# A change to a kernel

A Trainium2 kernel in Tile. Each change is traced through the code before it is run; then its result is given, and at the end why.

## The inputs

From the reference program:

~~~python
D_MODEL = 1024
BATCH = 1
SEQ = 512
DEPTH = 2
DA_HEADS = 4
DA_QK_DIM = 64
DA_V_DIM = 2 * DA_QK_DIM
DA_QK_WIDTH = DA_HEADS * 2 * DA_QK_DIM
DA_WIDTH = DA_HEADS * DA_V_DIM
ROPE_THETA = 500000.0
ROT_DIM = DA_QK_DIM // 4
Q_BLOCK = 128
HG_HEADS = 4
HG_K_DIM = 128
HG_V_DIM = 128
HG_K_WIDTH = HG_HEADS * HG_K_DIM
HG_V_WIDTH = HG_HEADS * HG_V_DIM
HG_CHUNK = 64
FFN_HIDDEN = -(-8 * D_MODEL // (3 * 256)) * 256
NORM_EPS = 1e-6
IN_SIZES = (DA_QK_WIDTH, DA_QK_WIDTH, DA_WIDTH,
            HG_K_WIDTH, HG_K_WIDTH, HG_K_WIDTH, HG_V_WIDTH, HG_V_WIDTH,
            D_MODEL, D_MODEL)
IN_WIDTH = sum(IN_SIZES)
DEPTH_2 = 1
N_Q_HEADS = 8
N_KV_HEADS = 2
HEAD_DIM = 64
Q_GROUP = N_Q_HEADS // N_KV_HEADS
ATTN_WIDTH = N_Q_HEADS * HEAD_DIM
KV_WIDTH = N_KV_HEADS * HEAD_DIM
WINDOW = 128
BLOCK = 128
N_BUCKETS = 32
MAX_DISTANCE = 128
NEG_INF = -1e30
SSM_WIDTH = D_MODEL // 2
SSM_GROUP = 16
SSM_GROUPS = SSM_WIDTH // SSM_GROUP
SSM_STATE = 64
DT_MIN = 1e-3
def setup_inputs(seed=0):
    out = dict(first_inputs(seed))
    for name, value in second_inputs(seed + 1).items():
        if name != "x":
            out[name + "_2"] = value
    return out
def setup_inputs(seed=0):
    import zlib
    import numpy as np
    out = dict(_drawn_inputs(seed))
    spreads = {}
    factors = {'da_norm': 3.727,
     'hg_norm': 6.02,
     'ffn_norm': 2.699,
     'sinks_2': 8.0,
     'lam_re_2': 64.0,
     'b_re_2': 3.062,
     'b_im_2': 3.071,
     'c_re_2': 3.086,
     'c_im_2': 3.091}
    for name, (base, spread) in spreads.items():
        noise = np.random.default_rng([zlib.crc32(name.encode()), seed]).standard_normal(out[name].shape)
        drawn = base * np.exp(spread * noise) if base else spread * noise
        out[name] = __import__('jax').numpy.asarray(drawn.astype(out[name].dtype))
    for name, factor in factors.items():
        out[name] = (out[name] * factor).astype(out[name].dtype)
    return out
~~~

## The kernel

This version passes the check below. Parts that the changes do not touch are left out, as marked.

~~~python
from contextlib import ExitStack
from itertools import chain
import math
import numpy as np
import concourse.bass as bass
import concourse.tile as tile
from concourse import mybir
from concourse._compat import with_exitstack
F32 = mybir.dt.float32
F32R = mybir.dt.float32r
I32 = mybir.dt.int32
U8 = mybir.dt.uint8
AF = mybir.ActivationFunctionType
ALU = mybir.AluOpType
AX = mybir.AxisListType
PSUM = bass.MemoryType.PSUM
D = 1024
S = 512
FH = 2816
EPS = 1e-6
# ... lines 21 to 58 left out
def model_kernel(ctx: ExitStack, tc: tile.TileContext, I, O, dbg=None):
    nc = tc.nc
    V, A, P, PE = nc.vector, nc.scalar, nc.gpsimd, nc.tensor
    def pool(stack, name, bufs=1, **kw):
# ... lines 63 to 69 left out
    xgp = pool(ctx, "xg")
# ... lines 71 to 78 left out
    def mm_ps():
        return mmp.tile([128, 512], F32, name="mm", tag="mm", bufs=3)
    def at_ps():
        return atp.tile([128, 512], F32, name="at", tag="at", bufs=2)
# ... lines 83 to 90 left out
    def mark(label):
        if dbg is not None and "_marks" in dbg:
            dbg["_marks"].append((label, int(nc.cur_bb.bb.instructions[-1].name.split("-")[1])))
    def dump(name, ap):
        if dbg is not None and name in dbg:
# ... lines 96 to 98 left out
    P.dma_start(out=prow0, in_=I["attn_norm"][0].rearrange("(a b) -> a b", b=128))
    A.dma_start(out=ident, in_=I["ident"])
# ... lines 101 to 107 left out
    V.tensor_scalar(out=ones, in0=ident, scalar1=0.0, scalar2=1.0, op0=ALU.mult, op1=ALU.add)
# ... lines 109 to 113 left out
    V.memset(eps2[:, 0:4], EPS * EPS)
    V.memset(eps2[:, 4:8], EPS)
# ... lines 116 to 122 left out
    def load_params(t0):
        nc.sync.dma_start(out=cf, in_=I["cf"])
        r0 = 0
        for name, n in PARAM_ROWS:
            ap = I[name]
# ... lines 128 to 131 left out
        da = I["da_lambda"]
        nc.sync.dma_start(out=lamt, in_=bass.AP(da.tensor, da.offset, [[0, 128], [64, 8], [1, 64]]))
        cmt = []
        for a, n, tag in ((0, 4, "hKT"), (4, 3, "hW1")):
            t = t0.tile([128, n, 128], I32, name=tag, tag=tag, bufs=1)
            nc.sync.dma_start(out=t, in_=I["cm"][:, a * 128:(a + n) * 128].rearrange("p (a b) -> p a b", b=128))
# ... lines 138 to 140 left out
    xg = xgp.tile([128, 8, 2, S], F32R, name="xg")
# ... lines 142 to 148 left out
    def x_store(m, src=None):
        A.dma_start(out=xd[:, m, :], in_=cur["x"][:, m, :] if src is None else src)
    def xs(k):
        return xg[:, k, 0, :], xg[:, k, 1, :]
    def col(name, i):
        return pcol[:, rows[name] + i:rows[name] + i + 1]
    def wsplit(raw, keep=None):
        n = raw.shape[1]
        p, nb = (wp, 6) if keep is None else (keep, 8)
        hi = p.tile([128, 512], F32R, name="whi", tag="whi", bufs=nb)
        lo = p.tile([128, 512], F32R, name="wlo", tag="wlo", bufs=nb)
        A.activation(out=hi[:, :n], in_=raw, func=AF.Copy)
        V.tensor_tensor(out=lo[:, :n], in0=raw, in1=hi[:, :n], op=ALU.subtract)
        return hi[:, :n], lo[:, :n]
    class WChunk:
        def __init__(self, W, k0, kn, c0, cn, loader=None, keep=None):
            self.raw = wp.tile([128, 1024], F32, name="wraw", tag="wraw", bufs=4)
            rv = self.raw[:, :kn * cn].rearrange("p (k c) -> p k c", c=cn)
            if loader is None:
                nc.sync.dma_start(out=rv, in_=W[k0 * 128:(k0 + kn) * 128, c0:c0 + cn].rearrange("(k p) c -> p k c", p=128))
            else:
                loader(rv)
            self.cn, self.n, self.parts, self.keep = cn, kn * cn, {}, keep
        def __call__(self, k, m):
            o = k * self.cn
            q = o // 512
            if q not in self.parts:
                self.parts[q] = wsplit(self.raw[:, q * 512:min(q * 512 + 512, self.n)], self.keep)
            o += m.start - q * 512
            return tuple(t[:, o:o + m.stop - m.start] for t in self.parts[q])
    def mm3(ps, ah, al, bh, bl, first, last):
        PE.matmul(out=ps, lhsT=ah, rhs=bh, start=first, stop=False)
        PE.matmul(out=ps, lhsT=ah, rhs=bl, start=False, stop=False)
        PE.matmul(out=ps, lhsT=al, rhs=bh, start=False, stop=last)
    def stack_split(src, dst):
        keys = dst.shape[1] == 4
        for c in range(2):
            own, other = slice(c * 64, c * 64 + 64), slice(64 - c * 64, 128 - c * 64)
            A.activation(out=dst[own, c, :], in_=src[own, :], func=AF.Copy)
            if keys:
                A.activation(out=dst[other, c, :], in_=src[own, :], func=AF.Copy)
                P.memset(dst[other, 2 + c, :].bitcast(F32), 0.0)
            V.tensor_tensor(out=dst[own, 2 + c, :] if keys else dst[other, c, :], in0=src[own, :], in1=dst[own, c, :],
                            op=ALU.subtract)
    def mm_stacked(pss, q, k):
        for c in range(2):
            PE.matmul(out=pss[c], lhsT=q[:, c, :], rhs=k[:, c, :], start=True, stop=False)
            PE.matmul(out=pss[c], lhsT=q[:, c, :], rhs=k[:, 2 + c, :], start=False, stop=True)
    def projA(W, c0, nm, xsf, K=8, kbase=0, loader=None, hooks=None):
        pss = [mm_ps() for _ in range(nm)]
        kc = 8 // nm
        for k0 in range(0, K, kc):
            kn = min(kc, K - k0)
            w = WChunk(W, kbase + k0, kn, c0, 128 * nm, loader and (lambda rv: loader(rv, k0, kn)))
            for ka in range(0, kn, 4 // nm):
                for m in range(nm):
                    for k in range(ka, min(kn, ka + 4 // nm)):
                        xh, xl = xsf(k0 + k)
                        wh, wl = w(k, slice(m * 128, (m + 1) * 128))
                        mm3(pss[m], wh, wl, xh, xl, k0 + k == 0, k0 + k == K - 1)
            if hooks is not None:
                next(hooks, None)
        return pss
    def projA3(specs, xsf, hooks=None):
        banks = [mm_ps(), mm_ps(), mm_ps(), at_ps(), at_ps(), hg_ps()]
        pss = [banks[0:2], [banks[2], banks[5]], banks[3:5]]
        for k0 in (0, 4):
            for (W, c0), ps in zip(specs, pss):
                w = WChunk(W, k0, 4, c0, 256)
                for ka in (0, 2):
                    for m in range(2):
                        for k in (ka, ka + 1):
                            xh, xl = xsf(k0 + k)
                            wh, wl = w(k, slice(m * 128, (m + 1) * 128))
                            mm3(ps[m], wh, wl, xh, xl, k0 + k == 0, k0 + k == 7)
                if hooks is not None:
                    next(hooks, None)
        return pss
    def rstd_cols(cps):
        n = cps.shape[1]
        c = stile([128, 4], "rc")[:, :n]
        V.tensor_scalar(out=c, in0=cps, scalar1=EPS, scalar2=None, op0=ALU.add)
        r = stile([128, 4], "rr")[:, :n]
        P.tensor_tensor(out=r, in0=c, in1=mhalf[:, :n], op=ALU.pow)
        return r
    def bcast_cols(r, tag="bc"):
# ... lines 235 to 239 left out
        bc = stile([128, 512], tag, bufs=1)[:, :n * 128]
        A.copy(out=bc, in_=bp)
        return bc
# ... lines 243 to 252 left out
    class Norm:
# ... lines 254 to 256 left out
        def on(self, m, x):
            sc = {} if self.pre is None else {"scale": self.pre[:, m:m + 1]}
# ... lines 259 to 265 left out
        def finish(self):
            self.cols = rstd_cols(sum_cols([self.ss], inv1024))
            yield
            self.bc = bcast_cols(self.cols)
            yield
    def split_gain(m, x, g):
        A.activation(out=xg[:, m, 0, :], in_=x, func=AF.Copy, scale=g)
        V.scalar_tensor_tensor(out=xg[:, m, 1, :], in0=x, scalar=g, in1=xg[:, m, 0, :], op0=ALU.mult, op1=ALU.subtract)
    class FirstNorm:
        def start(self, ah, va, vb, Win):
            self.xt = [ah.tile([128, 4, 512], F32, name="H4", tag="H4", bufs=2) for _ in range(2)]
            self.xm = [va[:, m, :] for m in range(4)] + [vb[:, m, :] for m in range(4)]
            self.ah, pre = ah, {}
            for q in range(4):
                nc.sync.dma_start(out=self.xt[q // 2][:, :, q % 2 * 256:q % 2 * 256 + 256],
                                  in_=I["x"][0, :, q * 256:q * 256 + 256].rearrange("(t p) c -> p t c", p=128))
                if q % 2 == 0:
                    pre[q] = WChunk(Win, q, 2, 1024, 512)
# ... lines 284 to 287 left out
            for _ in range(WARM):
# ... lines 289 to 292 left out
            for m in range(4):
                self.tile(m)
                if m % 2:
                    pre[0](m // 2, slice(0, 512))
            return pre
        def tile(self, m):
# ... lines 299 to 302 left out
            A.activation(out=xg[:, m, 0, :], in_=tp, func=AF.Copy, scale=g)
            V.scalar_tensor_tensor(out=xg[:, m, 1, :], in0=tp, scalar=g, in1=xg[:, m, 0, :],
# ... lines 305 to 308 left out
        def finish(self):
# ... lines 310 to 321 left out
            V.tensor_scalar(out=self.ms, in0=self.ms, scalar1=1.0 / 1024, scalar2=EPS, op0=ALU.mult, op1=ALU.add)
# ... lines 323 to 325 left out
            self.bc = bcast_cols(self.cols)
# ... lines 327 to 330 left out
        V.tensor_scalar(out=tmp, in0=ang, scalar1=1.0 / TWO_PI, scalar2=0.25 * shift, op0=ALU.mult, op1=ALU.add)
        V.tensor_scalar(out=tmp, in0=tmp, scalar1=MAGIC, scalar2=None, op0=ALU.add)
        V.tensor_scalar(out=tmp, in0=tmp, scalar1=-MAGIC, scalar2=None, op0=ALU.add)
        V.scalar_tensor_tensor(out=out, in0=tmp, scalar=-CW[0], in1=ang, op0=ALU.mult, op1=ALU.add)
        V.scalar_tensor_tensor(out=out, in0=tmp, scalar=-CW[1], in1=out, op0=ALU.mult, op1=ALU.add)
        V.scalar_tensor_tensor(out=out, in0=tmp, scalar=-CW[2], in1=out, op0=ALU.mult, op1=ALU.add)
        if shift:
            V.tensor_scalar(out=out, in0=out, scalar1=math.pi / 2, scalar2=None, op0=ALU.add)
        V.tensor_scalar(out=out, in0=out, scalar1=PI_LO, scalar2=-PI_LO, op0=ALU.min, op1=ALU.max)
# ... lines 340 to 346 left out
    def rope_tables(t0, ropeC, ropeS):
# ... lines 348 to 350 left out
        nc.sync.dma_start(out=pi, in_=I["positions"].to_broadcast([128, 512]))
        pf = t()
        V.tensor_copy(out=pf, in_=pi)
        V.tensor_scalar(out=pf, in0=pf, scalar1=fcol, scalar2=None, op0=ALU.mult)
# ... lines 355 to 357 left out
        V.tensor_scalar(out=ropeS, in0=ropeS, scalar1=sgn, scalar2=None, op0=ALU.mult)
        A.dma_start(out=roped[:, 0, :], in_=ropeC)
        A.dma_start(out=roped[:, 1, :], in_=ropeS)
    def small_tables(t0, lamt, cmt):
# ... lines 362 to 364 left out
        V.tensor_tensor(out=lpr, in0=lamt[:, 0::2, :], in1=lamt[:, 1::2, :], op=ALU.mult)
        lsum = stile([128, 4], "lsum", bufs=1)
        V.tensor_reduce(out=lsum, in_=lpr, axis=AX.X, op=ALU.add)
        P.tensor_tensor(out=lsum, in0=ecol[:, 0:4], in1=lsum, op=ALU.pow)
        V.tensor_tensor(out=fg, in0=pcol[:, rows["final_norm"]:rows["final_norm"] + 8],
                        in1=pcol[:, rows["norm_mix_pre_2"]:rows["norm_mix_pre_2"] + 8], op=ALU.mult)
        fn = pcol[:, rows["final_norm"]:rows["final_norm"] + 8]
        V.tensor_tensor(out=fgs, in0=fn, in1=fn, op=ALU.mult)
        V.tensor_scalar(out=fgs, in0=fgs, scalar1=EPS, scalar2=None, op0=ALU.add)
        half = stile([128, 8], "half", bufs=1)
        V.memset(half, 0.5)
        P.tensor_tensor(out=fgs, in0=fgs, in1=half, op=ALU.pow)
# ... lines 377 to 389 left out
        V.tensor_tensor(out=mx, in0=lg[:, :, 0, :], in1=lg[:, :, 1, :], op=ALU.max)
# ... lines 391 to 393 left out
        P.tensor_tensor(out=ex.rearrange("p a b c -> p (a b c)"), in0=ecol[:, 0:16],
                        in1=ex.rearrange("p a b c -> p (a b c)"), op=ALU.pow)
        yield
        den = sp.tile([128, 2, 4], F32, name="den")
        V.tensor_tensor(out=den, in0=ex[:, 0], in1=ex[:, 1], op=ALU.add)
        V.reciprocal(out=den, in_=den)
        for l in range(2):
            V.tensor_tensor(out=ex[:, l], in0=ex[:, l], in1=den, op=ALU.mult)
        V.tensor_tensor(out=lbc[:, 0], in0=ex[:, 0], in1=ex[:, 1], op=ALU.add)
        V.tensor_tensor(out=lbc[:, 0], in0=lbc[:, 0], in1=ex[:, 0], op=ALU.subtract)
        V.tensor_scalar(out=lbc[:, 1], in0=lbc[:, 0], scalar1=-1.0, scalar2=1.0, op0=ALU.mult, op1=ALU.add)
        yield
    def bias_table(sp):
        rb = stile([32, 8], "rb", bufs=1)
        P.dma_start(out=rb, in_=I["rel_bias_2"])
# ... lines 409 to 411 left out
        R = sp.tile([8, 384], F32, name="R")
        V.memset(R, NEG)
        V.tensor_copy(out=R[:, 128:256], in_=vp[0:8, 0:128])
        P.dma_start(out=Rd, in_=R)
        P.dma_start(out=Rx, in_=Rd.unsqueeze(1).to_broadcast([8, 128, 384]))
    def hl_split(src, dst):
        A.activation(out=dst[:, 0, :], in_=src, func=AF.Copy)
        V.tensor_tensor(out=dst[:, 1, :], in0=src, in1=dst[:, 0, :], op=ALU.subtract)
    def head_norm(out, gain, extra=None):
        ssq = stile([128, 4], "hss")
        for t in range(4):
            jk = stile([128, 128], "hjk")
            A.activation(out=jk, in_=out[:, t * 128:(t + 1) * 128], func=AF.Square, accum_out=ssq[:, t:t + 1])
        yield
        V.tensor_scalar(out=ssq, in0=ssq, scalar1=1.0 / 128, scalar2=EPS, op0=ALU.mult, op1=ALU.add)
        r = stile([128, 4], "rr")
        P.tensor_tensor(out=r, in0=ssq, in1=mhalf[:, 0:4], op=ALU.pow)
        yield
        ov = out.rearrange("p (a b) -> p a b", b=128)
        V.tensor_tensor(out=ov, in0=ov, in1=r.unsqueeze(2).to_broadcast([128, 4, 128]), op=ALU.mult)
# ... lines 432 to 435 left out
        if extra is None:
            A.activation(out=out, in_=tp, func=AF.Copy, scale=gain)
        else:
            V.scalar_tensor_tensor(out=out, in0=tp, scalar=gain, in1=extra, op0=ALU.mult, op1=ALU.mult)
        yield
    def gate(Wg, c0, p, tag, bufs, hooks=None):
        out = []
        for ps in projA(Wg, c0, 2, xs, hooks=hooks):
# ... lines 444 to 448 left out
    def gated(o, W, gA, loader=None, extra=iter(())):
        for mq in range(4):
            ya = projA(W, mq * 256, 2, lambda k: (o[:, k, 0, :], o[:, k, 1, :]), K=4,
                       loader=loader and (lambda rv, k0, kn: loader(rv, mq)))
            for j in range(2):
                g = gA[mq * 2 + j]
                V.tensor_tensor(out=g, in0=ya[j], in1=g, op=ALU.mult)
            next(extra, None)
    def gated_add(o, W, gA, gB, mrg, extra=iter(())):
        for mq in range(4):
            yb = projA(W, mq * 256, 2, lambda k: (o[:, k, 0, :], o[:, k, 1, :]), K=4)
            gb = gB(mq)
            for j in range(2):
                V.tensor_tensor(out=gb[j], in0=yb[j], in1=gb[j], op=ALU.mult)
                V.tensor_tensor(out=gb[j], in0=gb[j], in1=gA[mq * 2 + j], op=ALU.add)
                hl_split(gb[j], mrg[:, mq * 2 + j])
            next(extra, None)
    def attn_layer(l, nrm, xstack, setup=None):
        Win = I["w_in"][l]
        with ExitStack() as mst:
            with ExitStack() as st:
# ... lines 470 to 472 left out
                with ExitStack() as s2:
                    last = heads(l, Win, nrm, oA, oB, op_, pool(s2, "ah"))
                mp = pool(st, "mg")
                extra = iter(()) if setup is None else setup(mp)
                mark("gateA")
                gA = []
                for mq in range(4):
                    gA += gate(Win, 4096 + mq * 256, mp, "gA", 8, last)
                mark("w_a")
                oAs = mp.tile([128, 4, 2, 512], F32R, name="oAs", tag="oS")
                for h in range(4):
                    hl_split(oA[:, h, :], oAs[:, h])
                gated(oAs, I["w_a"][l], gA, extra=extra)
                mark("gateB")
                gB = []
                for mq in range(2):
                    gB.append(gate(Win, 5120 + mq * 256, mp, "gB", 4))
                    next(extra, None)
                mark("w_b")
                mrg = right_tile(mst, "mrg", [128, 8, 2, 512], F32R)
                oBs = mp.tile([128, 4, 2, 512], F32R, name="oBs", tag="oS")
                for h in range(4):
                    hl_split(oB[:, h, :], oBs[:, h])
                def gb(mq):
                    if mq < 2:
                        gB.append(gate(Win, 5120 + (mq + 2) * 256, mp, "gB", 4))
                    return gB[mq]
                gated_add(oBs, I["w_b"][l], gA, gb, mrg, extra)
                dump(f"oA{l}", oA)
                dump(f"oB{l}", oB)
            mark("w_o")
# ... lines 504 to 506 left out
            for mq in range(4):
                pss = projA(I["w_o"][l], mq * 256, 2, lambda k: (mrg[:, k, 0, :], mrg[:, k, 1, :]))
                for j in range(2):
                    m = mq * 2 + j
                    V.tensor_tensor(out=xT[:, m, :], in0=pss[j], in1=xT[:, m, :], op=ALU.add)
# ... lines 512 to 515 left out
    def heads(l, Win, nrm, oA, oB, op_, ah):
# ... lines 517 to 520 left out
        def projV(c0, dst, hooks=None, pre={}):
            banks = [mm_ps(), mm_ps(), mm_ps(), at_ps()]
            for k0 in range(0, 8, 2):
                w = pre.get(k0) or WChunk(Win, k0, 2, c0, 512)
                for k in range(2):
                    xh, xl = xs(k0 + k)
                    wh, wl = w(k, slice(0, 512))
                    for t in range(4):
                        ts_ = slice(t * 128, (t + 1) * 128)
                        mm3(banks[t], xh[:, ts_], xl[:, ts_], wh, wl, k0 + k == 0, k0 + k == 7)
                if hooks is not None:
                    next(hooks, None)
            rcol = nrm.cols
            for t in range(4):
                A.activation(out=dst[:, t, :], in_=banks[t], func=AF.Copy, scale=rcol[:, t:t + 1])
        def proj_rope(c0, tag):
            mark("proj_" + tag)
            ps = projA(Win, c0, 1, xs)[0]
# ... lines 539 to 544 left out
            dst = ah.tile([128, 2 if tag == "aq" else 4, 512], F32R, name=tag, tag=tag, bufs=2)
            stack_split(t1, dst)
            return dst
# ... lines 548 to 551 left out
        def proj_h(h, rest=None):
            mark(f"projH{h}")
# ... lines 554 to 572 left out
            ks = ah.tile([128, 512], F32, name="hks", tag="hks", bufs=1)
            V.tensor_tensor(out=ks, in0=H4[:, 0, :], in1=H4[:, 3, :], op=ALU.add)
            if rest is not None:
                rest()
                mark(f"projH{h}")
            dps = hg_ps()
            for b in range(4):
                sl = slice(b * 128, (b + 1) * 128)
                PE.matmul(out=dps[:, sl], lhsT=ks[:, sl], rhs=q[:, sl], start=True, stop=True)
# ... lines 582 to 588 left out
        def attn(h, q, k):
            o = mi_ps()
            for i in range(4):
                mark(f"attn{h}")
# ... lines 593 to 595 left out
                qs = slice(i * 128, (i + 1) * 128)
                pss = [at_ps(), at_ps()]
                mm_stacked(pss, q[:, :, qs], k)
                for c in range(2):
                    ps = pss[c]
                    V.tensor_reduce(out=mx[:, c:c + 1], in_=ps, axis=AX.X, op=ALU.max)
# ... lines 602 to 617 left out
                mark(f"attn{h}")
# ... lines 619 to 626 left out
        def hgrn(h, H4, F2, Wd, sg, KT):
# ... lines 628 to 630 left out
            for li, hh in enumerate(LEVELS + [128]):
                nb = 512 // (2 * hh)
                mark(f"hgrn{h}")
                if hh <= 64:
# ... lines 635 to 638 left out
                    for b in range(4):
                        sl = slice(b * 128, (b + 1) * 128)
# ... lines 641 to 644 left out
                else:
                    ps = hg_ps()
                    for b in range(4):
                        sl, tl = slice(b * 128, (b + 1) * 128), slice((b ^ 1) * 128, (b ^ 1) * 128 + 128)
# ... lines 649 to 652 left out
                for half in range(2):
                    v = H4[:, 2 * half:2 * half + 2, :].rearrange("p d (n two h) -> p d n two h", two=2, h=hh)
                    tgt = v[:, :, :, half, :]
                    mul = Tv[:, :, :, 1 - half]
                    if hh == 128 and half == 0:
                        for d in range(2):
                            for n in range(nb):
                                A.activation(out=tgt[:, d, n, :], in_=tgt[:, d, n, :], func=AF.Copy,
                                             scale=mul[:, d, n:n + 1])
                    elif hh == 1:
                        V.tensor_tensor(out=tgt.rearrange("p d n h -> p d (n h)"),
                                        in0=tgt.rearrange("p d n h -> p d (n h)"), in1=mul, op=ALU.mult)
                    else:
                        V.tensor_tensor(out=tgt, in0=tgt, in1=mul.unsqueeze(3).to_broadcast([128, 2, nb, hh]),
# ... lines 667 to 672 left out
            mark(f"hgrn{h}")
            vs = slice(h * 128, (h + 1) * 128)
            ps = hg_ps()
            for b in range(4):
                sl = slice(b * 128, (b + 1) * 128)
# ... lines 678 to 681 left out
            mark(f"hgrn{h}")
# ... lines 683 to 689 left out
            mark(f"hgrn{h}")
            o = hg_ps()
            for t in range(4):
                tl = slice(t * 128, (t + 1) * 128)
# ... lines 694 to 702 left out
        def both(*gens):
            gens = list(gens)
            while gens:
                for g in list(gens):
                    n = 2 if getattr(g, "__name__", "") == "hgrn" else 1
                    for _ in range(n):
# ... lines 709 to 711 left out
        mark("projV")
        hooks = nrm.finish()
        projV(1024, va, hooks, nrm.start(ah, va, vb, Win) if l == 0 else {})
        if l == 0:
            raw = load_params(ah)
            rope_tables(ah, Crs, Srs)
            small_tables(ah, *raw)
        mark("projV")
        projV(3072, vb, hooks)
        rbc = cur["rbc"] = nrm.bc
# ... lines 722 to 736 left out
    def ffn_layer(l, nrm, on_x, extra=None):
        xT = cur["x"]
        with ExitStack() as st:
# ... lines 740 to 742 left out
            acts = {}
            def up(j, pg=None, pu=None):
                mark("up")
                pg = pg or projA(I["w_gate"][l], j * 128, 2, xs)
# ... lines 747 to 752 left out
                pu = pu or projA(I["w_up"][l], j * 128, 2, xs)
                for i in range(2):
                    V.tensor_tensor(out=ss[i], in0=pu[i], in1=ss[i], op=ALU.mult)
                    a = fp.tile([128, 2, 512], F32R, name="a", tag="a", bufs=12)
                    hl_split(ss[i], a)
                    acts[j + i] = a
            def down(g, last):
                mark("down")
                g0, n = groups[g]
                for mq in range(4):
                    pss = projA(I["w_down"][l], mq * 256, 2, lambda k: (acts[g0 + k][:, 0, :], acts[g0 + k][:, 1, :]),
                                K=n, kbase=g0)
                    for i in range(2):
                        m = mq * 2 + i
                        t = fp.tile([128, 512], F32, name="dt", tag="dt", bufs=2)
                        V.tensor_tensor(out=t, in0=pss[i], in1=rbc, op=ALU.mult)
                        V.tensor_tensor(out=xT[:, m, :], in0=xT[:, m, :], in1=t, op=ALU.add)
                        if last:
                            on_x(m, xT[:, m, :])
            first = projA3([(I["w_gate"][l], 0), (I["w_up"][l], 0), (I["w_gate"][l], 256)], xs,
                           nrm.finish())
            rbc = nrm.bc
            for j in range(0, 22, 2):
                if j == 0:
                    up(j, first[0], first[1])
                elif j == 2:
                    up(j, first[2])
# ... lines 780 to 785 left out
                mark("extra")
                next(extra, None)
            for _ in extra:
# ... lines 789 to 797 left out
    def mul(o, a, b, eng=V):
        eng.tensor_tensor(out=o, in0=a, in1=b, op=ALU.mult)
    def sub(o, a, b, eng=V):
        eng.tensor_tensor(out=o, in0=a, in1=b, op=ALU.subtract)
    def add(o, a, b, eng=V):
        eng.tensor_tensor(out=o, in0=a, in1=b, op=ALU.add)
    def cmul(dr, di, ar, ai, br, bi, tmp, eng=V):
        mul(dr, ar, br, eng)
        mul(tmp, ai, bi, eng)
        sub(dr, dr, tmp, eng)
        mul(di, ar, bi, eng)
        mul(tmp, ai, br, eng)
# ... lines 810 to 812 left out
    def s5_setup(sp):
        fr, fi, abr, abi, e4c, e4s = (s5c[:, j, :] for j in range(6))
        raw = sp.tile([16, 3, 128], F32, name="praw")
        for j, nm in enumerate(("lam_re_2", "lam_im_2")):
            ap = I[nm]
            A.dma_start(out=raw[:, j, :], in_=bass.AP(ap.tensor, ap.offset, [[128, 16], [1, 128]]))
        ld = sp.tile([16, 2], F32, name="pld")
        ap = I["log_dt_2"]
        A.dma_start(out=ld, in_=bass.AP(ap.tensor, ap.offset, [[2, 16], [1, 2]]))
        P.tensor_tensor(out=ld, in0=ecol[0:16, 0:2], in1=ld, op=ALU.pow)
        yield
        V.tensor_copy(out=raw[:, 2, :].rearrange("p (a b) -> p a b", b=64),
# ... lines 825 to 827 left out
        for j in range(3):
            PE.transpose(tp[:, j * 16:(j + 1) * 16], raw[:, j, :], ident[0:16, 0:16])
        pp = sp.tile([128, 12, 16], F32, name="pp")
        V.tensor_copy(out=pp[:, 0:3, :], in_=tp[:, 0:48].rearrange("p (a b) -> p a b", b=16))
        lr, li, dt, th, mag, ct, sn, nr, den, t0, t1, t2 = (pp[:, j, :] for j in range(12))
        mul(th, li, dt)
        mul(t0, lr, dt)
# ... lines 835 to 838 left out
        mul(abr, mag, ct)
        mul(abi, mag, sn)
        V.tensor_scalar(out=nr, in0=abr, scalar1=-1.0, scalar2=None, op0=ALU.add)
        mul(den, lr, lr)
        mul(t0, li, li)
        add(den, den, t0)
        V.reciprocal(out=den, in_=den)
        mul(fr, nr, lr)
        mul(t0, abi, li)
        add(fr, fr, t0)
        mul(fr, fr, den)
        mul(fi, abi, lr)
        mul(t0, nr, li)
        sub(fi, fi, t0)
        mul(fi, fi, den)
        mul(mg4, mag, mag)
        mul(mg4, mg4, mg4)
        cc, ss_ = ct, sn
        for o1, o2 in ((t1, t2), (e4c, e4s)):
            mul(o1, cc, cc)
            mul(t0, ss_, ss_)
            sub(o1, o1, t0)
            mul(o2, cc, ss_)
# ... lines 862 to 865 left out
    def s5_params(sp, tiles):
        dsk = sp.tile([32, 16], F32, name="dsk")
        ap = I["d_skip_2"]
# ... lines 869 to 876 left out
        for i in tiles:
            bb = sp.tile([128, 2, 4, 16], F32, name="bb", tag="bb", bufs=1)
            for j, nm in enumerate(("b_re_2", "b_im_2")):
                ap = I[nm]
# ... lines 881 to 895 left out
            R = sp.tile([128, 2, 4, NC_], F32, name="Rt", tag="Rt", bufs=1)
# ... lines 897 to 903 left out
            while n < NC_:
# ... lines 905 to 907 left out
                if n < NC_:
                    mul(ec[:, 2, :], ec[:, 0, :], ec[:, 0, :], P)
                    mul(ec[:, 3, :], ec[:, 1, :], ec[:, 1, :], P)
                    mul(ec[:, 4, :], ec[:, 0, :], ec[:, 1, :], P)
# ... lines 912 to 915 left out
            for j, nm in enumerate(("c_re_2", "c_im_2")):
                ap = I[nm]
# ... lines 918 to 959 left out
    for l in range(2):
        with ExitStack() as xstack:
# ... lines 962 to 973 left out
            with ExitStack() as st:
                st.enter_context(tc.manual_schedule(engines={mybir.EngineType.Pool}))
                sp = pool(st, "s5p")
                extra = s5_params(sp, (2 * l, 2 * l + 1))
                ffn_layer(l, nrm, on_x, chain(lower_bounds(sp), extra) if l == 0 else extra)
            if l == 0:
                nrm1 = n1
            else:
# ... lines 982 to 999 left out
                Win = I["w_in_2"][0]
                first = projA3([(Win, 512), (Win, 768), (Win, 1024)], xs, both_norms())
# ... lines 1002 to 1004 left out
    def local_attention(lp, oL, kvp):
# ... lines 1006 to 1011 left out
        si = I["sinks_2"]
# ... lines 1013 to 1018 left out
        mark("kv")
        pad(lp, 992)
        kt = lp.tile([128, 512], F32, name="kt", tag="kt", bufs=1)
        V.tensor_tensor(out=kt, in0=kvp[0], in1=rbc, op=ALU.mult)
# ... lines 1023 to 1025 left out
        V.tensor_tensor(out=vt, in0=kvp[1], in1=rbc, op=ALU.mult)
# ... lines 1027 to 1032 left out
        mark("q2")
# ... lines 1034 to 1040 left out
        mark("local")
        for n in range(4):
# ... lines 1043 to 1045 left out
            for i0 in (0, 2):
                pvs = [at_ps().rearrange("p (a b) -> p a b", b=256) for _ in range(2)]
                qsl = slice(n * 128, (n + 1) * 128)
                ksl = slice((n - 1) * 128 + j0, (n + 1) * 128)
                for i in range(2):
                    mm_stacked([pvs[kv][:, i, j0:] for kv in range(2)], qs[i0 + i][:, :, qsl], kh[:, :, ksl])
                for kv in range(2):
# ... lines 1053 to 1057 left out
                    V.tensor_reduce(out=mx, in_=lg[:, :, j0:], axis=AX.X, op=ALU.max)
# ... lines 1059 to 1084 left out
    def s5(sp, U4, z):
        for i in range(4):
# ... lines 1087 to 1092 left out
            R = sp.tile([128, 2, 4, NC_], F32, name="R", tag="R", bufs=2)
            A.dma_start(out=R, in_=Rtd[:, :, 4 * i:4 * i + 4, :])
            ma = sp.tile([128, 4, NC_], F32, name="ma", tag="ma", bufs=1)
            A.copy(out=ma, in_=mg4[:, 4 * i:4 * i + 4].unsqueeze(2).to_broadcast([128, 4, NC_]))
            P.memset(ma[:, :, 0:1], 0.0)
            px = [at_ps(), at_ps()]
            for s in range(4):
                for ri in range(2):
                    PE.matmul(out=px[ri][:, s * NC_:(s + 1) * NC_], lhsT=BT[:, s, ri, :], rhs=U4[:, 4 * i + s, :],
                              start=True, stop=True)
            Rc, Rs = (R[:, j].rearrange("p s n -> p (s n)") for j in range(2))
            def big(tag, bufs=1):
                return sp.tile([128, 512], F32, name=tag, tag=tag, bufs=bufs)
            xr, xi, tq, tq2 = big("xr"), big("xi"), big("tq"), big("tq2")
            mul(xr, px[0], Rc)
            mul(tq, px[1], Rs)
            add(xr, xr, tq)
            mul(xi, px[1], Rc)
            mul(tq2, px[0], Rs)
            sub(xi, xi, tq2)
            mav = ma.rearrange("p s n -> p (s n)")
            for t in (xr, xi):
                V.tensor_tensor_scan(out=t, data0=mav, data1=t, initial=0.0, op0=ALU.mult, op1=ALU.add)
# ... lines 1116 to 1125 stand in the diff
            for s in range(4):
                PE.matmul(out=py[:, s * NC_:(s + 1) * NC_], lhsT=T[:, s, :], rhs=U4[:, 4 * i + s, :], start=True, stop=False)
                for ri, hs in enumerate((hr, hi)):
                    PE.matmul(out=py[:, s * NC_ + 1:(s + 1) * NC_], lhsT=CA[:, s, ri, :],
                              rhs=hs[:, s * NC_:(s + 1) * NC_ - 1], start=False, stop=ri == 1)
            z4 = big("z4", 2)
            A.activation(out=z4, in_=py, func=AF.Gelu_apprx_tanh)
            for j in range(C):
                A.dma_start(out=zd[128 * i:128 * i + 128, j, :].rearrange("(s r) n -> r s n", r=32),
                            in_=z4[32 * j:32 * j + 32, :].rearrange("p (s n) -> p s n", s=4))
            A.dma_start(out=z[:, i, :], in_=zd[128 * i:128 * i + 128].rearrange("p j n -> p (j n)"))
        yield
    post = ExitStack()
    with ExitStack() as mst:
        with ExitStack() as st:
            op_ = pool(st, "o2")
            oL = op_.tile([128, 4, 512], F32, name="oL")
            z = op_.tile([128, 4, 512], F32, name="z")
            gp_ = pool(st, "gates2")
            def aload(rv, mq):
                W = I["w_attn_branch_2"][0]
                for kv in range(2):
                    nc.sync.dma_start(out=rv[kv * 64:kv * 64 + 64, :, :],
                                      in_=W[kv * 256:kv * 256 + 256, mq * 256:(mq + 1) * 256]
                                      .rearrange("(i d) c -> d i c", d=64))
            with ExitStack() as s0:
                up_ = pool(s0, "u2")
                U4 = up_.tile([128, 16, NC_], F32, name="U4")
                with ExitStack() as s2:
                    lp = pool(s2, "la")
                    mark("u")
                    for i in range(2):
                        for j, ps in enumerate(first[1 + i]):
                            u = lp.tile([128, C, NC_], F32, name="u", tag="u", bufs=2)
                            V.tensor_tensor(out=u.rearrange("p j n -> p n j"), in0=ps.rearrange("p (n j) -> p n j", j=C),
                                            in1=rbc.rearrange("p (n j) -> p n j", j=C), op=ALU.mult)
                            A.dma_start(out=ud[256 * i + 128 * j:256 * i + 128 * j + 128], in_=u)
                    for j in range(C):
                        A.dma_start(out=U4[32 * j:32 * j + 32, :, :], in_=ud[:, j, :].rearrange("(s r) n -> r s n", r=32))
                    local_attention(lp, oL, first[0])
                ol_ = pool(s0, "ols")
                oLs = ol_.tile([128, 4, 2, 512], F32R, name="oLs")
                for i in range(4):
                    hl_split(oL[:, i, :], oLs[:, i])
                with ExitStack() as s2:
                    scan = s5(pool(s2, "s5"), U4, z)
                    def steps(n):
                        mark("s5")
                        for _ in range(n):
                            next(scan, None)
                    gA, gB = [], []
                    for mq in range(4):
                        mark("gateA2")
# ... lines 1179 to 1191 stand in the diff
            zs = mp.tile([128, 4, 2, 512], F32R, name="zs", tag="zz")
            for i in range(4):
                hl_split(z[:, i, :], zs[:, i])
            sg = mp.tile([128, 8, 512], F32, name="sg")
            zg = mp.tile([128, 4, 2, 512], F32R, name="zg", tag="zz")
            for i in range(2):
                for j, ps in enumerate(projA(I["w_glu_2"][0], i * 256, 2, lambda k: (zs[:, k, 0, :], zs[:, k, 1, :]), K=4)):
                    A.activation(out=sg[:, 2 * i + j, :], in_=ps, func=AF.Sigmoid)
            gB.append(gate(Win, 2304 + 768, gp_, "gB", 8))
            for i in range(4):
                gt = sg[:, 4 + i, :]
                V.tensor_tensor(out=gt.rearrange("p (n j) -> p n j", j=C),
                                in0=sg[:, i, :].rearrange("p (j n) -> p n j", j=C),
                                in1=z[:, i, :].rearrange("p (j n) -> p n j", j=C), op=ALU.mult)
                hl_split(gt, zg[:, i])
            mark("w_ssm")
            mrg = right_tile(mst, "mrg2", [128, 8, 2, 512], F32R, "mrg")
            gated_add(zg, I["w_ssm_branch_2"][0], gA, lambda mq: gB[mq], mrg)
        mark("w_out")
        x_load(post)
        xT = cur["x"]
        with ExitStack() as st:
# ... lines 1214 to 1217 left out
            for mq in range(2):
                pss = projA(I["w_out_2"][0], mq * 256, 2, lambda k: (mrg[:, k, 0, :], mrg[:, k, 1, :]))
                for j in range(2):
                    m = mq * 2 + j
                    pn.on(m, pss[j])
                    A.activation(out=yo[:, m, :], in_=pss[j], func=AF.Copy, scale=gpost[m])
            def hsl(hs):
                return slice(hs * 256, hs * 256 + 256)
            def last_pair(w, hs, p, k0, ps):
                for m in range(2):
                    for k in range(k0, k0 + 4):
                        wh, wl = w[p, k0](k - k0, slice(m * 128, (m + 1) * 128))
                        mm3(ps[p][:, m * 256:(m + 1) * 256], wh, wl, mrg[:, k, 0, hsl(hs)], mrg[:, k, 1, hsl(hs)],
                            m == 0 and k == 0, m == 1 and k == 7)
            def evac(hs, p, ps):
                sq = cur["xp"].tile([128, 512], F32, name="sq", tag="sq", bufs=2)
                A.activation(out=sq, in_=ps[p], func=AF.Square)
                for j in range(2):
                    A.activation(out=yo[:, 4 + 2 * p + j, hsl(hs)], in_=ps[p][:, hsl(j)], func=AF.Copy,
                                 scale=gpost[4 + 2 * p + j])
                ss = pn.ss[:, hsl(hs)]
                if p == 1:
                    return [ss, sq[:, hsl(0)], sq[:, hsl(1)]]
                for j in range(2):
                    V.tensor_tensor(out=ss, in0=ss, in1=sq[:, hsl(j)], op=ALU.add)
# ... lines 1243 to 1249 stand in the diff
                    V.scalar_tensor_tensor(out=xg[:, m, 1, hsl(hs)], in0=xm, scalar=g, in1=xg[:, m, 0, hsl(hs)],
                                           op0=ALU.mult, op1=ALU.subtract)
            w = {(p, k0): WChunk(I["w_out_2"][0], k0, 4, 512 + p * 256, 256, keep=keep) for p in range(2) for k0 in (0, 4)}
            ps = [[mm_ps(), mm_ps()], [mm_ps(), at_ps()]]
            for p in range(2):
                for k0 in (0, 4):
                    last_pair(w, 0, p, k0, ps[0])
                parts = evac(0, p, ps[0])
            last_pair(w, 1, 0, 0, ps[1])
            r = rstd_cols(sum_cols(parts, inv1024))
            last_pair(w, 1, 0, 4, ps[1])
            bc = bcast_cols(r)
            evac(1, 0, ps[1])
            residual(0, bc, 0, 3)
            last_pair(w, 1, 1, 0, ps[1])
            residual(0, bc, 3, 6)
            last_pair(w, 1, 1, 4, ps[1])
            parts = evac(1, 1, ps[1])
            residual(0, bc, 6, 8)
            Wf = I["w_ff_in_2"][0]
            banks = [mm_ps(), at_ps(), mm_ps(), mm_ps(), at_ps(), hg_ps()]
            first = [banks[0:2], banks[2:4], banks[4:6]]
            w = {(p, k0): WChunk(Wf, k0, 4, p * 256, 256, keep=keep) for p in range(2) for k0 in (0, 4)}
            def first_pair(hs, p, k0):
                for ka in (0, 2):
                    for m in range(2):
                        for k in (k0 + ka, k0 + ka + 1):
                            wh, wl = w[p, k0](k - k0, slice(m * 128, (m + 1) * 128))
                            mm3(first[p][m][:, hsl(hs)], wh, wl, xg[:, k, 0, hsl(hs)], xg[:, k, 1, hsl(hs)], k == 0, k == 7)
# ... lines 1279 to 1281 left out
            bc = bcast_cols(r, "hbc")
            residual(1, bc, 0, 4)
            first_pair(0, 1, 0)
            residual(1, bc, 4, 8)
# ... lines 1286 to 1290 left out
    with ExitStack() as st:
# ... lines 1292 to 1299 left out
        for k0 in (0, 4):
            w = WChunk(Wf, k0, 4, 512, 256)
            for ka in (0, 2):
                for m in range(2):
                    for k in (ka, ka + 1):
                        xh, xl = xs(k0 + k)
                        wh, wl = w(k, slice(m * 128, (m + 1) * 128))
                        mm3(first[2][m], wh, wl, xh, xl, k0 + k == 0, k0 + k == 7)
                token_major((k0 + ka, k0 + ka + 1))
        post.close()
        fp = pool(st, "ff2")
        gpb = fp.tile([128, D], F32, name="gpb")
        gp = I["norm_mlp_post_2"]
        A.dma_start(out=gpb, in_=bass.AP(gp.tensor, gp.offset, [[0, 128], [1, D]]))
        acc = fp.tile([128, 4, D], F32, name="acc")
        ssq = fp.tile([128, 4, 4], F32, name="ssq")
        r2 = fp.tile([128, 4], F32, name="r2")
        acts = {}
        def up(g):
            for j in range(g * 8, g * 8 + 8, 2):
                for i, ps in enumerate(first[j // 2] if j < 6 else projA(I["w_ff_in_2"][0], j * 128, 2, xs)):
                    t = hp.tile([128, 512], F32, name="t", tag="t", bufs=3)
                    A.activation(out=t, in_=ps, func=AF.Relu)
                    V.tensor_tensor(out=t, in0=t, in1=t, op=ALU.mult)
                    a = hp.tile([128, 2, 512], F32R, name="a", tag="a", bufs=16)
                    hl_split(t, a)
# ... lines 1326 to 1336 stand in the diff
            A.activation(out=jk, in_=acc[:, t, cq * 256:cq * 256 + 256], func=AF.Square, accum_out=ssq[:, t, cq:cq + 1])
        def evac(g, t, csl, o):
            dst = acc[:, t, csl]
            if g == 0:
                A.activation(out=dst, in_=o, func=AF.Copy, scale=r2[:, t:t + 1])
            else:
                V.scalar_tensor_tensor(out=dst, in0=o, scalar=r2[:, t:t + 1], in1=dst, op0=ALU.mult, op1=ALU.add)
        def down_half(g, ch):
            pss = [at_ps(), at_ps(), tp_ps(), mi_ps()] if ch == 0 else [mm_ps(), mm_ps(), mm_ps(), hg_ps()]
            csl = slice(ch * 512, ch * 512 + 512)
            for k0 in range(0, 8, 2):
                w = WChunk(W2, g * 8 + k0, 2, ch * 512, 512)
                for k in range(2):
                    for t in range(4):
                        a = acts[g * 8 + k0 + k]
                        tsl = slice(t * 128, (t + 1) * 128)
                        wh, wl = w(k, slice(0, 512))
                        mm3(pss[t], a[:, 0, tsl], a[:, 1, tsl], wh, wl, k0 + k == 0, k0 + k == 7)
            for t in range(4):
                evac(g, t, csl, pss[t])
                if g == 3:
                    for cq in (2 * ch, 2 * ch + 1):
                        squares(t, cq)
                    P.tensor_tensor(out=acc[:, t, csl], in0=acc[:, t, csl], in1=gpb[:, csl], op=ALU.mult)
        def down(g):
# ... lines 1362 to 1391 stand in the diff
                                       op0=ALU.mult, op1=ALU.add)
                rs = stile([128, 1], "frs")
                P.tensor_tensor(out=rs, in0=s1, in1=mhalf[:, 0:1], op=ALU.pow)
                return rs
            def store(t, rs):
                for hf in range(2):
                    cs = slice(hf * 512, hf * 512 + 512)
                    if t < 3 and hf == 1:
                        A.activation(out=acc[:, t, cs], in_=acc[:, t, cs], func=AF.Copy, scale=rs)
                        P.tensor_tensor(out=acc[:, t, cs], in0=acc[:, t, cs], in1=xk[:, t, cs], op=ALU.add)
                    else:
# ... lines 1403 to 1420 stand in the diff
            A.activation(out=acc[:, t, :], in_=xk[:, t, :], func=AF.Square, accum_out=ssq[:, t, 0:1])
        V.tensor_scalar(out=r2, in0=ssq[:, :, 0], scalar1=1.0 / 1024, scalar2=EPS, op0=ALU.mult, op1=ALU.add)
        V.reciprocal(out=r2, in_=r2)
        up(1)
        down(0)
        up(2)
        down(1)
        up(3)
        down(2)
        down(3)
        finish()
def kernel(**inputs):
    import concourse.bacc as _bacc
    from concourse.bass_utils import run_bass_kernel_spmd as _run
    nc = _bacc.Bacc("TRN2", target_bir_lowering=False, num_devices=1)
    arrays, I = {}, {}
    for name, a in list(inputs.items()) + list(shape_constants().items()):
        a = np.ascontiguousarray(a)
        arrays[f"in_{name}_dram"] = a
        I[name] = nc.dram_tensor(f"in_{name}_dram", a.shape, mybir.dt.from_np(a.dtype), kind="ExternalInput").ap()
    O = {"out": nc.dram_tensor("out_0_dram", (1, S, D), F32, kind="ExternalOutput").ap()}
    with tile.TileContext(nc) as tc:
        model_kernel(tc, I, O)
    r = _run(nc, [arrays], core_ids=[0])
    return r.results[0]["out_0_dram"]
~~~

## The check

Each version is built for the chip and then run in the instruction-level simulator with its race detector on. The run must end, and the outputs must be finite and agree with the reference within bounds. A version can fail by a data race, a semaphore race, a deadlock, NaN or inf, wrong values, a read of memory that it has not written, or a refusal by the build. The simulator fills memory that was never written with NaN and refuses most reads of bytes that still belong to an earlier tile. Tile gives a tile its slot at its first write; tiles of one tag take their slots in the order in which the code first writes them, while other ready work may be reordered; a deadlock over slots is found when the kernel is built.

## Change 1, to the kernel above

~~~diff
--- before.py
+++ after.py
@@ -1116,10 +1116,10 @@
             hr, hi = big("hr"), big("hi")
             tq3, tq4 = big("tq"), big("tq2")
             mul(hr, xr, Rc)
-            mul(tq3, xi, Rs, P)
+            mul(tq3, xi, Rs)
             sub(hr, hr, tq3)
             mul(hi, xi, Rc)
-            mul(tq4, xr, Rs, P)
+            mul(tq4, xr, Rs)
             add(hi, hi, tq4)
             yield
             py = hg_ps()
@@ -1179,13 +1179,12 @@
                         gA += gate(Win, 1280 + mq * 256, gp_, "gA", 8)
                         if mq == 3:
                             steps(1)
-                    mark("w_attn")
-                    gated(oLs, I["w_attn_branch_2"][0], gA, aload, extra=map(steps, (0, 1, 0, 1)))
                     for mq in range(3):
                         mark("gateB2")
                         gB.append(gate(Win, 2304 + mq * 256, gp_, "gB", 8))
-                        if mq < 2:
-                            steps(1)
+                        steps(1)
+                    mark("w_attn")
+                    gated(oLs, I["w_attn_branch_2"][0], gA, aload, extra=map(steps, (0, 1, 0, 0)))
             dump("oL", oL)
             mp = pool(st, "mg2")
             mark("glu")
@@ -1243,7 +1242,7 @@
             def residual(hs, bc, m0, m1):
                 for m in range(m0, m1):
                     ym, xm = yo[:, m, hsl(hs)], xT[:, m, hsl(hs)]
-                    (P if m % 2 else V).tensor_tensor(out=ym, in0=ym, in1=bc, op=ALU.mult)
+                    V.tensor_tensor(out=ym, in0=ym, in1=bc, op=ALU.mult)
                     V.tensor_tensor(out=xm, in0=xm, in1=ym, op=ALU.add)
                     g = col("norm_mlp_pre_2", m)
                     A.activation(out=xg[:, m, 0, hsl(hs)], in_=xm, func=AF.Copy, scale=g)
@@ -1326,11 +1325,12 @@
                     acts[j + i] = a
         W2 = I["w_ff_out_2"][0]
         sp3 = fp.tile([128, 4], F32, name="sp3")
-        def group(o, w, g, k0, t, ks, first, last):
+        def group(o, w, g, k0, t, ks, cs):
+            first = last = True
             tsl = slice(t * 128, (t + 1) * 128)
             for k in ks:
                 a = acts[g * 8 + k0 + k]
-                wh, wl = w(k, slice(0, 256))
+                wh, wl = w(k, cs)
                 mm3(o, a[:, 0, tsl], a[:, 1, tsl], wh, wl, first and k0 + k == 0, last and k0 + k == 7)
         def squares(t, cq):
             jk = fp.tile([128, 256], F32, name="jk", tag="jk", bufs=2)
@@ -1362,30 +1362,8 @@
             down_half(g, 0)
             if g < 3:
                 down_half(g, 1)
-                return
-            for cq in (2,):
-                pss = [mm_ps() for _ in range(2)]
-                csl = slice(cq * 256, cq * 256 + 256)
-                for k0 in (0, 4):
-                    w = WChunk(W2, g * 8 + k0, 4, cq * 256, 256)
-                    for ka in (0, 2):
-                        for t in range(4):
-                            group(pss[t // 2][:, (t % 2) * 256:(t % 2) * 256 + 256], w, g, k0, t, (ka, ka + 1),
-                                  t % 2 == 0, t % 2 == 1)
-                for t in range(4):
-                    o = pss[t // 2][:, (t % 2) * 256:(t % 2) * 256 + 256]
-                    dst = acc[:, t, csl]
-                    evac(g, t, csl, o)
-                    if g == 3:
-                        squares(t, cq)
-                        P.tensor_tensor(out=dst, in0=dst, in1=gpb[:, csl], op=ALU.mult)
-                        if cq == 2:
-                            V.tensor_reduce(out=sp3[:, t:t + 1], in_=ssq[:, t, 0:3], axis=AX.X, op=ALU.add)
-                            V.tensor_scalar(out=sp3[:, t:t + 1], in0=sp3[:, t:t + 1], scalar1=1.0 / 1024, scalar2=EPS,
-                                            op0=ALU.mult, op1=ALU.add)
         def finish():
-            w = {k0: WChunk(W2, 24 + k0, 4, 768, 256) for k0 in (0, 4)}
-            csl = slice(768, 1024)
+            w = {k0: WChunk(W2, 24 + k0, 2, 512, 512) for k0 in (0, 2, 4, 6)}
             def scaled(t):
                 s1 = stile([128, 1], "fs")
                 V.scalar_tensor_tensor(out=s1, in0=ssq[:, t, 3:4], scalar=1.0 / 1024, in1=sp3[:, t:t + 1],
@@ -1403,18 +1381,37 @@
                         V.scalar_tensor_tensor(out=acc[:, t, cs], in0=acc[:, t, cs], scalar=rs, in1=xk[:, t, cs],
                                                op0=ALU.mult, op1=ALU.add)
                     (A if t == 3 and hf == 1 else nc.sync).dma_start(out=O["out"][0, t * 128:(t + 1) * 128, cs], in_=acc[:, t, cs])
+            def columns(t, c0, cn):
+                o = mm_ps()[:, 0:cn]
+                for k0 in (0, 2, 4, 6):
+                    group(o, w[k0], 3, k0, t, range(2), slice(c0 - 512, c0 - 512 + cn))
+                dst = acc[:, t, c0:c0 + cn]
+                V.scalar_tensor_tensor(out=dst, in0=o, scalar=r2[:, t:t + 1], in1=dst, op0=ALU.mult, op1=ALU.add)
+                for cq in range(c0 // 256, (c0 + cn) // 256):
+                    squares(t, cq)
+                return dst
+            def gain(dst, c0, cn):
+                V.tensor_tensor(out=dst, in0=dst, in1=gpb[:, c0:c0 + cn], op=ALU.mult)
+            def partial(t, n):
+                V.tensor_reduce(out=sp3[:, t:t + 1], in_=ssq[:, t, 0:n], axis=AX.X, op=ALU.add)
+                V.tensor_scalar(out=sp3[:, t:t + 1], in0=sp3[:, t:t + 1], scalar1=1.0 / 1024, scalar2=EPS,
+                                op0=ALU.mult, op1=ALU.add)
             rs = None
             for t in range(4):
-                o = mm_ps()[:, 0:256]
-                for k0 in (0, 4):
-                    group(o, w[k0], 3, k0, t, range(4), True, True)
-                dst = acc[:, t, csl]
-                V.scalar_tensor_tensor(out=dst, in0=o, scalar=r2[:, t:t + 1], in1=dst, op0=ALU.mult, op1=ALU.add)
-                squares(t, 3)
-                if t > 0:
+                if t < 3:
+                    dst, c0, cn = columns(t, 512, 512), 512, 512
+                else:
+                    dst = columns(t, 512, 256)
+                    if rs is not None:
+                        store(t - 1, rs)
+                        rs = None
+                    gain(dst, 512, 256)
+                    dst, c0, cn = columns(t, 768, 256), 768, 256
+                partial(t, 3)
+                if rs is not None:
                     store(t - 1, rs)
                 rs = scaled(t)
-                V.tensor_tensor(out=dst, in0=dst, in1=gpb[:, csl], op=ALU.mult)
+                gain(dst, c0, cn)
             store(3, rs)
         up(0)
         for t in range(4):
~~~

### Trace

1. The hunks, in order.
   - `s5`: `mul(tq3, xi, Rs)` and `mul(tq4, xr, Rs)` move from Pool to Vector. Tags `tq`, `tq2`.
   - Gate phase: the three `gateB2` gates now come before `gated(oLs, ...)`. The step counts change. Tags `gA`, `gB`, `wraw`, `whi`, `wlo`, `mm`.
   - `residual`: the product `ym * bc` is always on Vector.
   - `group`: `first`/`last` become constants, and the column slice becomes the argument `cs`.
   - `down`: the cq = 2 block is removed, with its two `mm` banks, `squares`, the gain on Pool, and the `sp3` writes.
   - `finish`: `w` becomes four chunks of [2 rows, 512 columns] instead of two of [4 rows, 256].
   - `finish`: `columns`, `gain` and `partial` are added. The loop does 512 columns for t = 0..2, and 256 + 256 for t = 3.

2. `s5`. Both products take SBUF operands `xi`/`xr` and `Rs`, which are legal on Vector. All operands are full-partition tiles starting at partition 0, so the two SBUF inputs start in one quadrant. `sub(hr, hr, tq3)` follows with a real data dependence, which the framework turns into a wait. Nothing is left open.

3. Are all parts of the scan still drained? The printed yields of `s5` are one per trip (after `add(hi, hi, tq4)`) and one at the end, so five `next` calls finish it. Any yield in lines 1087 to 1092 is left out.
   - Before: 1 (gateA, mq 3) + 2 (map 0,1,0,1) + 2 (gateB) = 5.
   - After: 1 + 3 + 1 (map 0,1,0,0) = 5.
   
   The fifth call writes the last `z[:, 3, :]`, before `hl_split(z[:, i, :], ...)`. The totals agree.

4. Slots in the reordered gates. `gB` holds 3 * 2 = 6 tiles, and the later gate makes 8 of 8. `gA` holds 8 of 8, all written before `gated` reads them. Each `projA` there uses two of three `mm` banks, and its chunks are used only inside the call. `oLs` is in a pool of `s0`, still open. No held slot is exceeded.

5. `residual`. `ym` and `xm` are SBUF slices, and `bc` is the SBUF tile from `bcast_cols`. Vector accepts all three. The next Vector instruction reads `ym` with a tracked dependence. Harmless.

6. `group` indices. `WChunk(W2, 24 + k0, 2, 512, 512)` fills 2 * 512 = 1024 elements of the [128, 1024] `wraw` tile.
   - `w(k, cs)` has o = k * 512 and q = k, then o becomes `m.start`.
   - For t = 0, cs = slice(0, 512). For t = 3, cs = slice(0, 256) and then slice(256, 512).
   - `start` is true only at k0 + k = 0, and `stop` at k0 + k = 7 on the third product.
   
   Each output is one bank at most (512 fp32), with one group per bank. Arithmetic and flags are right.

7. Removed block: is every writer of its bytes replaced? `acc[:, t, 512:1024]` holds groups 0..2 from `down_half(g, 1)`, and `columns` adds group 3 to it. `ssq[:, t, 0:2]` comes from `down_half(3, 0)`. `ssq[:, t, 2]` and `[:, t, 3]` come from `squares` in `columns`. `partial(t, 3)` writes `sp3` before `scaled(t)` reads it. For t = 3, `ssq[:, 3, 2]` is written in the first `columns` call, ahead of `partial`. `store(t - 1, rs)` follows `gain` of the previous trip. No unwritten read here.

8. How many raw slots do the four chunks hold? `wraw` has bufs=4 and `w` makes four tiles. Each raw tile is read only by its splits, which happen at first use. The earlier `down_half(3, 0)` chunks release theirs. Four of four fits.

9. How many split tiles stay live? `wsplit` says `p, nb = (wp, 6) if keep is None else (keep, 8)`, and `finish` passes no `keep`, so `whi` and `wlo` have six slots each. `self.parts[q]` caches a split for the life of the chunk.
   - Before: 2 chunks * (4 * 256 / 512) = 4 splits, within 6.
   - After: 4 chunks * (2 * 512 / 512) = 8 splits, against 6.

10. The loop by hand. In t = 0, `columns(0, 512, 512)` asks for:
   - k0 = 0: splits 0, 1
   - k0 = 2: splits 2, 3
   - k0 = 4: splits 4, 5, which fill the six slots
   - k0 = 6: split 6, whose `A.activation(out=hi...)` is the first write of a seventh `whi` tile.
   
   It needs the slot of one of splits 0 to 5, say split 0. That tile is freed only after all its accessors. Trip t = 1 calls `w[0](0, ...)`, finds q in `self.parts`, and returns the same split 0 tile. Trips t = 2 and both calls of t = 3 do likewise. So split 6 waits for the matmuls of t = 3 on split 0, or on another of the six, which are reused alike.

11. Could reordering rescue it, by running the later trips' products on splits 0..5 before t = 0 finishes? Each `columns` call takes one `mm` tile, and `mm` has bufs=3.
   - t = 0, 1 and 2 take three banks. None can be released before its `V.scalar_tensor_tensor(out=dst, in0=o, ...)`, which needs the products of k0 = 6 and therefore splits 6 and 7.
   - The first call of t = 3 needs a fourth `mm` tile, so it waits until one of these three banks is released.
   
   With split 0 standing for any of the six and the bank of t = 0 for any of the three, the chain is: split 6 → release of split 0 → t = 3 matmul on split 0 → `mm` slot of t = 0 → evacuation of t = 0 → k = 6 product of t = 0 → split 6. It closes whatever order the scheduler picks for ready work. `wlo` has the same cycle.

12. Does other code with eight cached splits show the same cycle? The `w_out_2` and `w_ff_in_2` dictionaries hold four chunks of two splits each, which is eight, and they pass `keep=keep`, which selects 8 buffers. The new dictionary has eight without it. Step 9's count therefore stands.

13. Are the remaining new instructions legal? `gain` on Vector reads `acc` and `gpb`, both in SBUF. `columns` has one PSUM input. `a` has bufs=16 and holds groups 2 and 3, so `acts[24..31]` are still live. `acts` reads inside `finish` add no new requirement.

14. Weighing. No value, range or operand fault was found in the `s5`, gate, residual or tail arithmetic. The one fault is the slot cycle of steps 10 and 11, which needs no particular timing. It should appear when slots are assigned at build time, before any simulated value exists. The forecast is a deadlock over the `whi`/`wlo` slots in `finish`.

Verdict before the run: it deadlocks (chance of passing: 3 in 100).

### Result

The version deadlocked.

~~~text
DeadlockException: Deadlock detected!
Tile whi_19422 (needed by I-19424, InstActivation from kernel.py::160) is waiting for a slot of tag 'whi' (without tag= or offset=, a tile's tag is its name) of pool 'wts' (bufs=6); all of that tag's slots are held by whi_19380, whi_19387, whi_19394, whi_19401, whi_19408, whi_19415.
Tile mm_19532 (needed by I-19533, InstMatmult from kernel.py::180) is waiting for a slot of tag 'mm' (without tag= or offset=, a tile's tag is its name) of pool 'mmps' (bufs=3); all of that tag's slots are held by mm_19379, mm_19448, mm_19490.
If the tiles on a line above must be live at the same time, raise bufs= for their tag or give some of them another tag.
  line 1439, in kernel: with tile.TileContext(nc) as tc:
~~~

## Trying a fix

Steps 9 to 11 found this: whi_19422 is split 6 against bufs=6, and mm_19532 is the fourth bank against bufs=3. A repair supplies eight live pairs; eight slots of tag `a` fall free after `down(2)`, so the shared pool `wts` need not grow.

~~~diff
--- before.py
+++ after.py
@@ -1365,4 +1365,9 @@
         def finish():
             w = {k0: WChunk(W2, 24 + k0, 2, 512, 512) for k0 in (0, 2, 4, 6)}
+            for c in w.values():
+                for q in range(2):
+                    s = hp.tile([128, 2, 512], F32R, name="a", tag="a", bufs=16)
+                    hl_split(c.raw[:, q * 512:q * 512 + 512], s)
+                    c.parts[q] = (s[:, 0, :], s[:, 1, :])
             def scaled(t):
                 s1 = stile([128, 1], "fs")
~~~

Group 3 holds eight `a` tiles, and the eight split pairs take the slots that group 2 leaves after `down(2)`: 16 of 16, with no new space. `parts` is filled beforehand, so `finish` asks for no `whi` or `wlo`, and each `mm` bank can be evacuated. The main risk is a value fault or race that the build failure hid; the trace and the tail's arithmetic show none. Chance of passing: 90 in 100.

The patched version passed the check.

The patched version passed in the simulator; it was not run on a chip. The run confirms that 16 slots of `a` hold the eight pairs beside group 3, and that the fault hid no other that the check sees. The patch cures the fault for the check. It gives up splitting at first use: all eight pairs are now written ahead of the first product in code order. No hunk was tested alone.

## Why change 1 failed

A slot returns only after every accessor of its tile, and tiles of one tag are first written in code order; both are rules of the framework. Splits reused on every trip therefore have to fit their tag together, unless the trips have enough output slots to reach the last use first. Before the change, four cached splits stayed within the six slots, so the three `mm` slots could turn over.

On a chip. The build stops while the instructions are being ordered, so no program exists and nothing reaches a chip.

The trace in hindsight. The forecast was right. Step 9 found the count of eight against six; steps 10 and 11 decided the outcome by closing the ring.

The remark in step 11 that `wlo` "has the same cycle" follows from the same count, but the message names only `whi`. Step 3 left any yield in the left-out lines of `s5` open, and the failing build did not settle it. The patched version keeps the `s5`, gate-order and `residual` edits and the column loop of `finish`, so the check accepts them together.

To carry over. When a dictionary of chunks caches its splits and a later loop reuses them on every trip, count chunks times splits per chunk against the `bufs` of the split tag. If they do not fit, check whether the output tag has enough slots for the last use of the oldest splits to run before the first trip is evacuated. Here the last trip takes two `mm` tiles, and its second also uses split 0, so that last use needs a fifth `mm` tile.
